# A change to a kernel

A Trainium2 kernel in Tile. Each change is traced through the code before it is run; then its result is given, and at the end why.

## The inputs

From the reference program:

~~~python
D_MODEL = 1024
BATCH = 1
SEQ = 1024
DEPTH = 2
N_EVEN = (DEPTH + 1) // 2
N_ODD = DEPTH // 2
DN_ALPHA = (2.0 * DEPTH) ** 0.25
DN_BETA = (8.0 * DEPTH) ** -0.25
RNN_WIDTH = D_MODEL // 2
RNN_HEADS = 8
RNN_HEAD_DIM = RNN_WIDTH // RNN_HEADS
CONV_WIDTH = 4
RG_C = 8.0
MLA_HEADS = 8
MLA_NOPE = 64
MLA_ROPE = 32
MLA_V = 64
MLA_Q_RANK = D_MODEL // 4
MLA_KV_RANK = D_MODEL // 8
MLA_WIDTH = MLA_HEADS * MLA_V
ROPE_THETA = 10000.0
Q_BLOCK = 128
AB_WIDTH = RNN_WIDTH + MLA_WIDTH
AB_IN = RNN_WIDTH + AB_WIDTH + MLA_Q_RANK + MLA_KV_RANK + MLA_ROPE
SSD_INNER = 2 * D_MODEL
SSD_HEAD_DIM = 64
SSD_HEADS = SSD_INNER // SSD_HEAD_DIM
SSD_GROUPS = 4
SSD_STATE = 128
SSD_CHUNK = 128
SSD_CONV_DIM = SSD_INNER + 2 * SSD_GROUPS * SSD_STATE
SSD_IN = SSD_INNER + SSD_CONV_DIM + SSD_HEADS
DEPTH_2 = 1
HEAD_DIM = 64
W_CONV = D_MODEL // 2
W_ATTN = D_MODEL - W_CONV
N_CONV_GROUPS = W_CONV // HEAD_DIM
N_ATTN_HEADS = W_ATTN // HEAD_DIM
CONV_K = 3
D_FF = 4 * D_MODEL
def setup_inputs(seed=0):
    out = dict(first_inputs(seed))
    for name, value in second_inputs(seed + 1).items():
        if name != "x":
            out[name + "_2"] = value
    return out
def setup_inputs(seed=0):
    import zlib
    import numpy as np
    out = dict(_drawn_inputs(seed))
    spreads = {}
    factors = {'ab_gate_a_b': 8.0,
     'ab_gate_x_b': 8.0,
     'mla_q_norm': 8.0,
     'mla_kv_norm': 8.0,
     'ssd_conv_b': 3.063,
     'g_ple_2': 39.678,
     'ab_conv_b': 2.729}
    for name, (base, spread) in spreads.items():
        noise = np.random.default_rng([zlib.crc32(name.encode()), seed]).standard_normal(out[name].shape)
        drawn = base * np.exp(spread * noise) if base else spread * noise
        out[name] = __import__('jax').numpy.asarray(drawn.astype(out[name].dtype))
    for name, factor in factors.items():
        out[name] = (out[name] * factor).astype(out[name].dtype)
    return out
~~~

## The kernel

This version passes the check below. Parts that the changes do not touch are left out, as marked.

~~~python
import math
from contextlib import ExitStack, contextmanager
import concourse.bass as bass
import concourse.tile as tile
from concourse import mybir
from concourse._compat import with_exitstack
F32 = mybir.dt.float32
F32R = mybir.dt.float32r
I32 = mybir.dt.int32
AF = mybir.ActivationFunctionType
A = mybir.AluOpType
AX = mybir.AxisListType
PSUM = bass.MemoryType.PSUM
T = 1024
D = 1024
# ... lines 16 to 22 stand in the diff
INV_FREQ = [
    1.0, 0.5623413324356079, 0.3162277638912201, 0.17782793939113617,
    0.10000000149011612, 0.05623412877321243, 0.0316227748990059, 0.017782794311642647,
# ... lines 26 to 29 left out
_VN = [("conv_w", 16), ("conv_b", 4), ("ga_b", 4), ("gx_b", 4), ("lam", 4), ("qn", 2), ("kvn", 1),
       ("ln1_g", 8), ("ln1_b", 8), ("sconv_w", 96), ("sconv_b", 24), ("dt_b", 1), ("a_log", 1),
# ... lines 32 to 38 left out
class K:
    def __init__(self, ctx, tc, d, taps, stop):
        self.tc, self.nc, self.d = tc, tc.nc, d
        self.ctx = ctx
        self.taps, self.stop = taps, stop
        nc = self.nc
        self.cp = ctx.enter_context(tc.tile_pool(name="cp", bufs=1))
        self.wp = ctx.enter_context(tc.tile_pool(name="wp", bufs=3))
# ... lines 47 to 59 stand in the diff
            self.ap = pool("ap")
            self.pp = pool("pp", space=PSUM)
            yield
    def v(self, name, i=0, n=1):
        o, _ = VEC[name]
        return self.vec[:, o + i:o + i + n]
    def mark(self, s):
        MARKS.append((s, self.uid))
    def nm(self, s):
        self.uid += 1
        return f"{s}_{self.uid}"
    def tap(self, name, ap):
        if name in self.taps:
            self.nc.sync.dma_start(self.taps[name], ap)
    def P(self, nm, w=T):
        return self.ap.tile([128, w], F32, tag="P", bufs=self.ns, name=self.nm(nm))
    def R(self, nm):
        return self.ap.tile([128, T], F32R, tag="P", bufs=self.ns, name=self.nm(nm))
    def g(self):
        return self.pp.tile([128, T], F32, tag="g", bufs=2, name=self.nm("g"))
    def t1(self):
        return self.pp.tile([128, HN], F32, tag="t", bufs=self.nt, name=self.nm("t"))
    def u1(self):
        return self.pp.tile([128, HN], F32, tag="u", bufs=4 - self.nt - self.npv, name=self.nm("u"))
    @staticmethod
    def hs(t):
        return [t[:, 0:HN], t[:, HN:T]]
    def prs(self, hi, lo):
        return self.hs(hi), self.hs(lo)
# ... lines 89 to 98 left out
    def X(self):
        return [self.prs(hi, lo) for hi, lo in zip(self.XH, self.XL)]
    def weights(self, ap, kt):
        nc = self.nc
        out = []
        for c in range(0, kt, 4):
            n = min(4, kt - c) * 128
            raw = self.wp.tile([128, HN], F32, tag="wr", bufs=3, name=self.nm("wr"))
            hi = self.wp.tile([128, HN], F32R, tag="wh", bufs=3, name=self.nm("wh"))
            lo = self.wp.tile([128, HN], F32R, tag="wl", bufs=3, name=self.nm("wl"))
# ... lines 109 to 114 left out
    def mm3(self, ps, w, a, start, stop):
        nc = self.nc
        nc.tensor.matmul(ps, w[0], a[0], start=start, stop=False)
        nc.tensor.matmul(ps, w[0], a[1], start=False, stop=False)
        nc.tensor.matmul(ps, w[1], a[0], start=False, stop=stop)
# ... lines 120 to 123 left out
    def gemm_full(self, ap, act, kt=None):
        w = self.weights(ap, kt or len(act))
        ps = self.g()
        self.gemm2(ps, w, act)
        return ps
    def halves(self, ws, act):
        out = [self.P("hv") for w in ws]
        for n in range(2):
            for o, w in zip(out, ws):
                ps = self.t1()
                self.gemm(ps, self.weights(w, len(act)), act, n)
                self.nc.scalar.copy(o[:, n * HN:n * HN + HN], ps)
        return out
    def gemm2(self, ps, w, act):
        kt = len(w)
        for k in range(kt):
            for n in range(2):
                s = slice(n * HN, n * HN + HN)
                self.mm3(ps[:, s], w[k], (act[k][0][n], act[k][1][n]), k == 0, k == kt - 1)
    def lo(self, eng, out, src, hi):
        eng.tensor_tensor(out, src, hi.bitcast(F32), op=A.subtract)
    def consts(self):
        nc, cp, d = self.nc, self.cp, self.d
        self.ident = cp.tile([128, 128], F32, name="ident")
# ... lines 148 to 157 stand in the diff
        nc, n = self.nc, out.shape[0]
        nc.scalar.preload_act_table_set("natural_log_exp_and_others")
        nc.scalar.activation(out, ps, AF.Ln, scale=scale, bias=self.eps_ap(eps)[:n])
        nc.scalar.activation(out, out, AF.Exp, scale=-0.5, bias=self.eps_ap(math.log(times))[:n] if times != 1.0 else 0.0)
    def eps_ap(self, eps):
        if not hasattr(self, "_eps"):
            self._eps = {}
        if eps not in self._eps:
            t = self.cp.tile([128, 1], F32, name=self.nm("eps"))
# ... lines 167 to 169 left out
    def rope_tables(self):
        nc = self.nc
        R = slice(64, 128)
        pi = self.ap.tile([128, T], I32, tag="P", bufs=self.ns, name="pos_i")
# ... lines 174 to 177 left out
        nc.vector.tensor_copy(ang[R], pi[R])
        nc.vector.tensor_scalar(ang[R], ang[R], fc[R, 0:1], None, op0=A.mult)
        kk = self.P("kk")
        nc.vector.tensor_scalar(kk[R], ang[R], 0.15915494309189535, 12582912.0, op0=A.mult, op1=A.add)
        nc.vector.tensor_scalar(kk[R], kk[R], -12582912.0, None, op0=A.add)
        c1 = 6.28125
        r1 = 2 * math.pi - c1
        c2 = math.floor(r1 * 2 ** 17) / 2 ** 17
        c3 = r1 - c2
        for c in (c1, c2, c3):
            nc.vector.scalar_tensor_tensor(ang[R], kk[R], -c, ang[R], op0=A.mult, op1=A.add)
        nc.vector.tensor_scalar(ang[R], ang[R], math.pi - 1e-6, -math.pi + 1e-6, op0=A.min, op1=A.max)
        cs = self.cs = self.P("cs")
        nc.vector.scalar_tensor_tensor(ang[64:96], ang[64:96], -1.0, ang[64:96], op0=A.mult, op1=A.max)
        hp = self.ph.tile([128, 1], F32, name="hp")
# ... lines 193 to 260 stand in the diff
        hb = self.ph.tile([128, 8], F32, name="half_b")
        nc.vector.tensor_scalar(hb[:, 0:4], v("ga_b", 0, 4), 0.5, None, op0=A.mult)
        nc.vector.tensor_scalar(hb[:, 4:8], v("gx_b", 0, 4), 0.5, None, op0=A.mult)
        sp = self.ph.tile([128, 16], F32, name="sp")
# ... lines 265 to 268 left out
        nc.vector.tensor_tensor(sp[:, 0:4], sp[:, 0:4], sp[:, 8:12], op=A.add)
# ... lines 270 to 272 left out
        wgh, wgl = R("wgh"), R("wgl")
        nc.sync.dma_start(wg, self.d["w_gate"])
        nc.scalar.copy(wgh, wg)
        self.lo(nc.gpsimd, wgl, wg, wgh)
        ys, st = [], {}
        def conv(i):
            ps = self.gemm_full(wi[4 + i], X)
            xb = P("xb")
            nc.scalar.copy(xb, ps)
            xc = P("xc")
            nc.scalar.activation(xc, ps, AF.Identity, scale=v("conv_w", 12 + i), bias=v("conv_b", i))
            for k in range(3):
                s = 3 - k
                nc.vector.scalar_tensor_tensor(xc[:, s:], xb[:, :T - s], v("conv_w", 4 * k + i), xc[:, s:], op0=A.mult, op1=A.add)
            xch, xcl = R("xch"), R("xcl")
            nc.scalar.copy(xch, xc)
            self.lo(nc.gpsimd, xcl, xc, xch)
            st[i] = xc, xch, xcl
        def rec(i):
            xc, xch, xcl = st.pop(i)
            tg = [P("ta"), P("ti")]
            for j in range(2):
                c = (j * 4 + i) * 128
                w = [(wgh[:, c:c + 128], wgl[:, c:c + 128])]
                for n in range(2):
                    ps = self.t1()
                    self.gemm(ps, w, [self.prs(xch, xcl)], n)
                    nc.scalar.activation(tg[j][:, n * HN:n * HN + HN], ps, AF.Tanh, scale=0.5, bias=hb[:, 4 * j + i:4 * j + i + 1])
            ta, ti = tg
            nc.vector.scalar_tensor_tensor(ti, ti, 1.0, xc, op0=A.add, op1=A.mult)
            u, e = P("u"), P("e")
            nc.scalar.activation(u, ta, AF.Tanh, scale=sp[:, 4 + i:5 + i], bias=sp[:, 4 + i:5 + i])
            nc.scalar.activation(e, ta, AF.Exp, scale=sp[:, 8 + i:9 + i], bias=sp[:, 8 + i:9 + i])
            nc.vector.tensor_scalar(e, e, 0.5, 0.5, op0=A.mult, op1=A.add)
            nc.vector.scalar_tensor_tensor(ta, u, 1.0, e, op0=A.add, op1=A.mult)
            nc.vector.scalar_tensor_tensor(e, ta, 2.0, e, op0=A.subtract, op1=A.mult)
            nc.vector.scalar_tensor_tensor(ta, u, 1.0, e, op0=A.subtract, op1=A.mult)
# ... lines 310 to 324 stand in the diff
            ps = self.t1()
            for p in range(4):
                nc.tensor.transpose(ps[:, p * 128:p * 128 + 128], vf[p][:, kt * 128:kt * 128 + 128], self.ident)
            o = dst[kt].rearrange("p (h c d) -> p h c d", h=8, c=2)
            s = ps.rearrange("p (h d) -> p h d", h=8)
            nc.scalar.copy(o[:, :, 0, :], s)
            self.lo(nc.vector, o[:, :, 1, :], s, o[:, :, 0, :])
    def av(self, h, sb, Pn, V, PT, out):
        nc = self.nc
        if sb % 2 == 0:
            self.pv = self.u1() if not self.npv else self.pp.tile([128, HN], F32, tag="pv", bufs=self.npv, name=self.nm("pv"))
        pv = self.pv[:, sb % 2 * 256:sb % 2 * 256 + 256]
        nk = 2 * sb + 2
        for k0 in range(0, nk, 2):
            ps = self.t1()
            th, tl = PT[self.pt_i // 2 % 2]
            o = self.pt_i % 2 * HN
            self.pt_i += 1
            last = k0 + 2 == nk
            for j in range(2):
                for qi in range(2):
                    if last and j == 1 and qi == 0:
                        continue
                    c = j * 256 + qi * 128
                    nc.tensor.transpose(ps[:, c:c + 128], Pn[qi][:, (k0 + j) * 128:(k0 + j) * 128 + 128], self.ident)
            for x in [slice(0, 256), slice(384, 512)] if last else [slice(0, 512)]:
                y = slice(o + x.start, o + x.stop)
                nc.scalar.copy(th[:, y], ps[:, x])
                self.lo(nc.vector, tl[:, y], ps[:, x], th[:, y])
            for j in range(2):
                kt = k0 + j
                w = V[kt][:, h * 128:h * 128 + 128]
                c0 = 128 if kt == nk - 1 else 0
                s = slice(o + j * 256 + c0, o + j * 256 + 256)
                nc.tensor.matmul(pv[:, c0:256], w, th[:, s], start=kt == 0, stop=False)
                nc.tensor.matmul(pv[:, c0:256], w, tl[:, s], start=False, stop=kt == nk - 1)
        if sb % 2:
# ... lines 362 to 398 stand in the diff
            out = self.pair("pn", sb)
            for i, p_ in zip((2 * sb, 2 * sb + 1), out):
                W = 128 * (i + 1)
                ps = self.spsum(OPT['SA'], W)
                q = (qh[:, i * 128:i * 128 + 128], ql[:, i * 128:i * 128 + 128])
                for c in range(0, W, HN):
                    e = min(W, c + HN)
# ... lines 406 to 412 stand in the diff
                nc.scalar.activation(p_, ps[:, :W], AF.Exp, bias=m, accum_out=r)
                nc.vector.reciprocal(r, r)
                nc.gpsimd.tensor_tensor(p_, p_, r.to_broadcast([128, W]), op=A.mult)
# ... lines 416 to 440 stand in the diff
        ps = ps or self.t1()
        self.gemm(ps, w, act, n)
        nc.sync.dma_start(t[m][n], res[m * 128:m * 128 + 128, n * HN:n * HN + HN])
        nc.vector.scalar_tensor_tensor(t[m][n], t[m][n], alpha, ps, op0=A.mult, op1=A.add)
        if acc is not None:
            if m == 1:
                nc.vector.tensor_tensor(acc, t[0][n], t[1][n], op=A.add)
            elif m:
# ... lines 449 to 465 stand in the diff
        nc.tensor.matmul(ps, self.ones, a2, start=True, stop=True)
        self.rstd_from(a2, ps, 1.0 / D, 1e-5)
        for m in range(8):
            nc.vector.tensor_tensor(t[m][n], t[m][n], a2, op=A.mult)
            nc.scalar.activation(t[m][n], t[m][n], AF.Identity, scale=v(gname, m), bias=v(bname, m))
    def split_x(self, n, t):
        nc = self.nc
        s = slice(n * HN, n * HN + HN)
# ... lines 474 to 505 stand in the diff
        wi = d["wb_in"]
        mask01 = self.ph.tile([128, 128], F32, name="mask01")
        nc.sync.dma_start(mask01, d["mask01"])
        reset = P("reset")
        nc.sync.dma_start(reset[0:32], d["reset"])
        hw = self.ph.tile([128, 120], F32, name="hw")
        o = VEC["sconv_w"][0]
        nc.vector.tensor_scalar(hw, self.vec[:, o:o + 120], 0.5, None, op0=A.mult)
        first = self.halves([wi[m] for m in range(OPT['FB'])], X)
        ps = first.pop(0)
        H = slice(0, 32)
        dt, e, cs = P("dt"), P("e"), P("cs")
# ... lines 518 to 526 left out
        nc.vector.tensor_tensor_scan(cs[H], reset[H], e[H], 0.0, op0=A.mult, op1=A.add)
# ... lines 528 to 535 left out
        for j, src in enumerate((dt, w2, cs)):
# ... lines 537 to 615 left out
        def stage1(u, cpair):
# ... lines 617 to 654 left out
            for c in range(2):
# ... lines 656 to 661 left out
                hn = self.ph.tile([128, 256], F32, tag="hs", bufs=2, name=self.nm("hs"))
# ... lines 663 to 670 left out
                hl = self.ph.tile([128, 256], F32R, tag="hl", bufs=4, name=self.nm("hl"))
# ... lines 672 to 675 left out
        def stage2(u, cpair):
# ... lines 677 to 684 left out
            for c in range(2):
                if prev[c]:
                    hh, hl = prev[c]
# ... lines 688 to 723 left out
            sq = et
# ... lines 725 to 748 left out
        fill = {}
# ... lines 750 to 767 left out
        for j, (u, c) in enumerate(steps):
            last = c == 3 and u % 2
# ... lines 770 to 797 left out
    def finish_b(self):
# ... lines 799 to 801 left out
        for n in range(2):
# ... lines 803 to 805 left out
            for k in range(12, 16):
# ... lines 807 to 809 left out
                hi, lo = self.XH[k - 12][:, s], self.XL[k - 12][:, s]
                nc.scalar.copy(hi, y)
                self.lo(nc.gpsimd, lo, y, hi)
                if n == 0:
                    act.append(self.prs(self.XH[k - 12], self.XL[k - 12]))
        for n in range(2):
            s = slice(n * HN, n * HN + HN)
            acc = self.h("acc")
            for m in range(8):
                self.out_part(n, m, [self.d["wb_out"][i][:, 1024:2048] for i in range(8)], act, self.x1p, t, 1.0, acc)
            self.layernorm(n, t, acc, "ln2_g", "ln2_b")
            for m in range(8):
                nc.sync.dma_start(self.x2d[m * 128:m * 128 + 128, s], t[m][n])
                if f"x2_{m}" in self.taps:
                    nc.sync.dma_start(self.taps[f"x2_{m}"][:, s], t[m][n])
            self.rms_split(n, t, "g_mix")
    def rms_split(self, n, t, gname):
        nc, v = self.nc, self.v
# ... lines 828 to 845 stand in the diff
        nc.tensor.matmul(ps, self.ones, a2, start=True, stop=True)
        self.rstd_from(a2, ps, 1.0 / D, 1e-6)
        return a2
    def group_norm(self, y, gname):
        nc, v = self.nc, self.v
        ps = self.u1()
        for p in range(4):
            sq = self.h("sq")
            nc.scalar.activation(sq, y[p], AF.Square)
            nc.tensor.matmul(ps[0:8], self.sel[:, 8 * p:8 * p + 8], sq, start=p == 0, stop=p == 3)
        r = self.h("r8")
        self.rstd_from(r[0:8], ps[0:8], 1.0 / 64, 1e-6)
        for p in range(4):
            ps = self.u1()
            nc.tensor.matmul(ps, self.selT[:, 128 * p:128 * p + 128], r[0:8], start=True, stop=True)
            nc.vector.scalar_tensor_tensor(y[p], y[p], v(gname, p), ps, op0=A.mult, op1=A.mult)
    def split_h(self, y):
        hi, lo = self.h("hh", F32R), self.h("hl", F32R)
        self.nc.scalar.copy(hi, y)
        self.lo(self.nc.gpsimd, lo, y, hi)
        return hi, lo
# ... lines 867 to 871 left out
    def project_c(self):
        nc, v, P, R, d = self.nc, self.v, self.P, self.R, self.d
        X = self.X()
        wi = d["wc_in"]
# ... lines 876 to 896 left out
        vf = []
# ... lines 898 to 908 left out
        self.qkd = [[self.dp.tile([512, T], F32, name=f"{x}{y}d") for y in "hl"] for x in "qk"]
        for p in range(4):
            for x in range(2):
                ps = self.gemm_full(wi[16 + 4 * x + p], X)
                hi, lo = R("qh"), R("ql")
# ... lines 914 to 918 left out
    def attend_c(self):
        nc, v, P, R, d = self.nc, self.v, self.P, self.R, self.d
# ... lines 921 to 927 left out
        V = self.XH
        PT = [(self.XL[0], self.XL[1]), (self.XL[2], self.XL[3])]
        self.pt_i = 0
        kl = self.ph.tile([128, T], F32R, name="kl")
        y, st = {}, {}
        t = [[None, None] for m in range(8)]
        rows = lambda h: (slice(64 * (h % 2), 64 * (h % 2) + 64), slice(64 - 64 * (h % 2), 128 - 64 * (h % 2)))
        def load(half, h):
            a, b = rows(h)
            r = slice(64 * h, 64 * h + 64)
            qst, khh = self.XL[4 + h % 2], self.XL[6 + h % 2]
            (qh, ql), (kh, klo) = self.qkd
            q, k = slice(half * HN, half * HN + HN), slice(0, half * HN + HN)
            for dst, src, c in ((qst[a], qh, q), (khh[a], kh, k), (khh[b], kh, k), (qst[b], ql, q), (kl[a], klo, k)):
                nc.sync.dma_start(dst[:, c].bitcast(F32), src[r, c])
        def scores(h, sb):
# ... lines 944 to 946 left out
            for i, sg, kp in zip((2 * sb, 2 * sb + 1), out, self.pair("kp", sb)):
                W = 128 * (i + 1)
                ps = self.spsum(OPT['SC'], W)
                qc = slice(i * 128, i * 128 + 128)
                for c in range(0, W, HN):
                    e = min(W, c + HN)
                    last = e == W
# ... lines 954 to 966 left out
        def finish(h, sb):
            pr, j = divmod(h, 2)
            half = sb // 2
            if (half, pr) not in y:
                y[half, pr] = self.h("y")
            self.av(h, sb, st.pop((h, sb)), V, PT, y[half, pr][64 * j:64 * j + 64])
        act = [None] * 8
        def conv_act(n):
            for i in range(4):
                x = self.h("cv")
                nc.sync.dma_start(x, self.cvd[i * 128:i * 128 + 128, n * HN:n * HN + HN])
                hi, lo = self.split_h(x)
                act[i] = ([hi] * 2, [lo] * 2)
        def attn_act(n):
            ys = [y[n, p] for p in range(4)]
            self.group_norm(ys, "g_attn")
            for i in range(4):
                hi, lo = self.split_h(ys[i])
                act[4 + i] = ([hi] * 2, [lo] * 2)
# ... lines 986 to 1021 stand in the diff
        nch = 8
        def up(c):
            new = lambda nm: self.hs(self.R(nm)) if c % 2 else [self.h(nm, F32R), self.h(nm, F32R)]
            hid = [(new("hh"), new("hl")) for j in range(4)]
            def evac(j, halves, ps, q):
                nc.scalar.activation(q, ps, AF.Relu)
                nc.vector.scalar_tensor_tensor(q, ps, 0.0, q, op0=A.max, op1=A.mult)
                for i, n in enumerate(halves):
                    hi, lo = hid[j][0][n], hid[j][1][n]
                    nc.scalar.copy(hi, q[:, i * HN:i * HN + HN])
                    self.lo(nc.gpsimd, lo, q[:, i * HN:i * HN + HN], hi)
# ... lines 1033 to 1061 left out
    def phase_e(self, t, out):
        nc, v, P, R, d = self.nc, self.v, self.P, self.R, self.d
        X = self.X()
        p = []
        for k in range(2):
            raw, hi, lo = P("p"), R("ph"), R("pl")
# ... lines 1068 to 1071 left out
        for n in range(2):
            s = slice(n * HN, n * HN + HN)
            for m in range(8):
                w = self.weights(d["w_pg"][m], 8)
                w2 = self.weights(d["w_pp"][m], 2)
                pg, pp = self.t1(), self.g()[:, :HN]
                self.gemm(pg, w, X, n)
# ... lines 1079 to 1082 left out
                nc.vector.tensor_tensor(t[m][n], t[m][n], sg, op=A.add)
            r = self.rms(n, t)
            for m in range(8):
                nc.vector.tensor_tensor(t[m][n], t[m][n], r, op=A.mult)
# ... lines 1087 to 1096 stand in the diff
            self.phase_b()
            self.mark("ssd")
            self.finish_b()
# ... lines 1100 to 1106 stand in the diff
            self.mark("mlp")
            self.phase_e(t, out)
        self.mark("ple")
def _cols(a):
    return a.reshape(-1, 128).T
# ... lines 1112 to 1114 left out
def _layout(i):
# ... lines 1116 to 1119 left out
    o["xT"] = a["x"][0].T
    o["pos"] = a["positions"].astype(np.int32).reshape(1, T)
    w = a["ab_w_in"][0]
    x_rnn, gate, c_q, c_kv, k_r = np.split(w, [512, 1536, 1792, 1920], axis=1)
# ... lines 1124 to 1193 left out
def tile_kernel(ctx, tc, d, out, taps=None):
# ... lines 1195 to 1208 left out
~~~

## The check

Each version is built for the chip and then run in the instruction-level simulator with its race detector on. The run must end, and the outputs must be finite and agree with the reference within bounds. A version can fail by a data race, a semaphore race, a deadlock, NaN or inf, wrong values, a read of memory that it has not written, or a refusal by the build. The simulator fills memory that was never written with NaN and refuses most reads of bytes that still belong to an earlier tile. Tile gives a tile its slot at its first write; tiles of one tag take their slots in the order in which the code first writes them, while other ready work may be reordered; a deadlock over slots is found when the kernel is built. The race detector takes semaphore waits and drains, with what follows from them, as order. Queue order serves between TensorE's matmuls and transposes, except in the row-tile case below; on another engine it does not order a compute instruction's write after an earlier compute instruction's read, whatever the distance. It also counts as data races, when nothing orders them, two engines on one PSUM bank and 32-partition quadrant, reads included; two matmuls from different row tiles of one tiling mode into one bank and quadrant; and two Pool instructions in which different Q7 cores both read or both write the same 16 partitions, the cores being counted from each operand's start partition. A wait on an engine's compute instruction covers its earlier compute instructions. Most reads of SBUF or PSUM bytes last written under another tensor's name are refused, padding included.

## Change 1, to the kernel above

~~~diff
--- before.py
+++ after.py
@@ -16,7 +16,7 @@
 HN = 512
 NEG = -1.0e30
 MARKS = []
-OPT = dict(DA=3, DC=3, NA=25, NB=23, HB=7, SA='t', SC='g', FB=4, NP=11, NH=34, TA=3, TC=3)
+OPT = dict(c1=0, DA=3, DC=3, NA=29, PA=8, HA=34,  NB=23, HB=7, SA='g', SC='g', FB=4, NP=11, NH=34, TA=3, TC=3)
 ALPHA = 2.0 ** 0.5
 MLA_SCALE = 96.0 ** -0.5
 SB_SCALE = 64.0 ** -0.5
@@ -47,13 +47,12 @@
         self.dp = ctx.enter_context(tc.tile_pool(name="dp", bufs=1, space=bass.MemoryType.DRAM))
         cp = self.cp
         self.vec = cp.tile([128, NVEC], F32, name="vec")
-        nc.sync.dma_start(self.vec, d["vec"])
         self.XH = [cp.tile([128, T], F32R, name=f"XH{k}") for k in range(8)]
         self.XL = [cp.tile([128, T], F32R, name=f"XL{k}") for k in range(8)]
         self.uid = 0
     @contextmanager
-    def phase(self, ns, nh, nt=2, npv=0):
-        self.ns, self.nh, self.nt, self.npv = ns, nh, nt, npv
+    def phase(self, ns, nh, nt=2, npv=0, tmp_p=False):
+        self.ns, self.nh, self.nt, self.npv, self.tmp_p = ns, nh, nt, npv, tmp_p
         with ExitStack() as c:
             pool = lambda nm, **kw: c.enter_context(self.tc.tile_pool(name=self.nm(nm), bufs=1, reuse_waits="tile", **kw))
             self.ph = pool("ph")
@@ -148,10 +147,6 @@
         nc.sync.dma_start(self.ident, d["ident"])
         self.ident_r = cp.tile([128, 128], F32R, name="ident_r")
         nc.vector.tensor_copy(self.ident_r, self.ident)
-        m = self.P("m_raw")
-        nc.sync.dma_start(m[:, :128], d["mask_le"])
-        self.mask_le = self.ph.tile([128, 128], F32R, name="mask_le")
-        nc.vector.tensor_copy(self.mask_le, m[:, :128])
         self.ones = cp.tile([128, 128], F32, name="ones")
         nc.vector.memset(self.ones, 1.0)
     def rstd_from(self, out, ps, scale, eps, times=1.0):
@@ -193,68 +188,130 @@
         nc.vector.memset(hp, math.pi / 2)
         nc.scalar.activation(cs[64:96], ang[64:96], AF.Sin, scale=-1.0, bias=hp[64:96])
         nc.scalar.activation(cs[96:128], ang[96:128], AF.Sin, scale=fc[96:128, 1:2])
-    def phase_a(self):
-        nc, v, P, R = self.nc, self.v, self.P, self.R
-        X = self.X()
-        for k in range(8):
+    def start(self, wi):
+        nc, P, R = self.nc, self.P, self.R
+        ps = [self.hs(self.g()), self.hs(self.g()), [self.t1(), self.t1()], [self.u1(), self.u1()]]
+        w = [(P("wr"), R("wh"), R("wl")) for m in range(4)]
+        def wload(m, c):
+            s = slice(c * HN, c * HN + HN)
+            raw, hi, lo = (x[:, s] for x in w[m])
+            nc.sync.dma_start(raw, wi[m][:, s])
+            nc.scalar.copy(hi, raw)
+            self.lo(nc.gpsimd, lo, raw, hi)
+        def xload(k):
             raw = P("xr")
             nc.sync.dma_start(raw, self.d["xT"][k * 128:k * 128 + 128, :])
             nc.scalar.copy(self.XH[k], raw)
             self.lo(nc.vector, self.XL[k], raw, self.XH[k])
+        wload(0, 0)
+        xload(0)
+        for m in range(1, 4):
+            wload(m, 0)
+        for k in range(1, 4):
+            xload(k)
+        for m in range(4):
+            wload(m, 1)
+        for k in range(4, 8):
+            xload(k)
+        X = self.X()
+        for k in range(8):
+            c = slice(k * 128, k * 128 + 128)
+            for m in range(4):
+                for n in range(2):
+                    self.mm3(ps[m][n], (w[m][1][:, c], w[m][2][:, c]), (X[k][0][n], X[k][1][n]), k == 0, k == 7)
+        return ps
+    def phase_a(self):
+        nc, v, P, R, d = self.nc, self.v, self.P, self.R, self.d
+        wi = d["wa_in"]
+        ps = self.start(wi)
+        X = self.X()
+        nc.sync.dma_start(self.vec, d["vec"])
         self.consts()
         self.rope_tables()
         cq = [(R("cqh"), R("cql")) for i in range(2)]
         ckv = (R("ckvh"), R("ckvl"))
-        RQ = self.ap.tile([128, T], F32, tag="P", bufs=self.ns, name="RQ")
-        RKV = self.ap.tile([128, T], F32, tag="P", bufs=self.ns, name="RKV")
-        wi = self.d["wa_in"]
-        def normed(ms, outs, gname, rst, inv_n, times=1.0):
+        RQ, RKV = P("RQ"), P("RKV")
+        def evac(src, outs, gname):
             acc = None
-            for i, m in enumerate(ms):
-                ps = self.gemm_full(wi[m], X)
+            for i, p in enumerate(src):
                 hi, lo = outs[i]
-                nc.scalar.mul(hi, ps, v(gname, i))
-                nc.vector.scalar_tensor_tensor(lo, ps, v(gname, i), hi.bitcast(F32), op0=A.mult, op1=A.subtract)
                 sq = P("sq")
-                nc.scalar.activation(sq, ps, AF.Square)
+                for n in range(2):
+                    s = slice(n * HN, n * HN + HN)
+                    nc.scalar.mul(hi[:, s], p[n], v(gname, i))
+                    nc.vector.scalar_tensor_tensor(lo[:, s], p[n], v(gname, i), hi[:, s].bitcast(F32), op0=A.mult, op1=A.subtract)
+                    nc.scalar.activation(sq[:, s], p[n], AF.Square)
                 if acc is not None:
                     nc.vector.tensor_tensor(sq, sq, acc, op=A.add)
                 acc = sq
-            ps = self.g()
+            return acc
+        def norm(acc, rst, inv_n, times=1.0):
             for n in range(2):
                 s = slice(n * HN, n * HN + HN)
-                nc.tensor.matmul(ps[:, s], self.ones, acc[:, s], start=True, stop=True)
-            self.rstd_from(rst, ps, inv_n, 1e-6, times)
-        normed([0, 1], cq, "qn", RQ, 1.0 / 256, MLA_SCALE)
-        normed([2], [ckv], "kvn", RKV, 1.0 / 128)
-        KH = [R("KH") for i in range(2)]
-        KL = [R("KL") for i in range(2)]
-        ps = self.gemm_full(wi[3], X)
-        kr = P("kr")
-        nc.vector.tensor_tensor(kr[64:128], ps[64:128], self.cs[64:128], op=A.mult)
+                ps = self.t1()
+                nc.tensor.matmul(ps, self.ones, acc[:, s], start=True, stop=True)
+                self.rstd_from(rst[:, s], ps, inv_n, 1e-6, times)
+        sq, skv = evac(ps[:2], cq, "qn"), evac(ps[2:3], [ckv], "kvn")
+        norm(sq, RQ, 1.0 / 256, MLA_SCALE)
+        norm(skv, RKV, 1.0 / 128)
+        kr, krh, krl = P("kr"), R("krh"), R("krl")
+        for n in range(2):
+            s = slice(n * HN, n * HN + HN)
+            nc.vector.tensor_tensor(kr[64:128, s], ps[3][n][64:128], self.cs[64:128, s], op=A.mult)
         nc.vector.tensor_tensor(kr[64:96], kr[64:96], kr[96:128], op=A.add)
-        for i in range(2):
-            for r in (slice(64, 96), slice(96, 128)):
-                nc.scalar.copy(KH[i][r], kr[64:96])
-                self.lo(nc.vector, KL[i][r], kr[64:96], KH[i][r])
+        nc.scalar.copy(krh[64:96], kr[64:96])
+        self.lo(nc.vector, krl[64:96], kr[64:96], krh[64:96])
+        self.krd = [self.dp.tile([32, T], F32, name=f"kr{y}d") for y in "hl"]
+        for dst, src in zip(self.krd, (krh, krl)):
+            nc.sync.dma_start(dst, src[64:96].bitcast(F32))
         nc.vector.tensor_tensor(RQ[64:128], RQ[64:128], self.cs[64:128], op=A.mult)
-        y, last = self.rglru(X)
+        conv, rec, ys = self.rglru(X)
+        conv(0)
+        if OPT["c1"]:
+            conv(1)
+        kvp = [self.prs(*ckv)]
+        vf = []
+        for p in range(4):
+            ps = self.gemm_full(d["wv"][p], kvp)
+            t = P("vf")
+            nc.vector.tensor_tensor(t, ps, RKV, op=A.mult)
+            vf.append(t)
+        self.qd = [self.dp.tile([1024, T], F32, name=f"q{y}d") for y in "hl"]
+        self.kd = [self.dp.tile([512, T], F32, name=f"k{y}d") for y in "hl"]
+        def spill(ps, f, dst, k):
+            x, hi, lo = P("x"), R("hi"), R("lo")
+            nc.vector.tensor_tensor(x, ps, f, op=A.mult)
+            nc.scalar.copy(hi, x)
+            self.lo(nc.vector if k % 2 else nc.gpsimd, lo, x, hi)
+            for a, b in zip(dst, (hi, lo)):
+                nc.sync.dma_start(a[k * 128:k * 128 + 128, :], b.bitcast(F32))
+        cqp = [self.prs(*c) for c in cq]
+        for h in range(8):
+            if h % 2 == 0:
+                spill(self.gemm_full(d["wk"][h // 2], kvp), RKV, self.kd, h // 2)
+            spill(self.gemm_full(d["wuq"][h], cqp), RQ, self.qd, h)
+        if not OPT["c1"]:
+            conv(1)
+        conv(2)
+        rec(0)
+        conv(3)
+        rec(1)
         self.ya = self.dp.tile([512, T], F32, name="ya")
         self.gd = self.dp.tile([512, T], F32, name="gd")
         for i in [4, 5, 6, 7, 0, 1, 2, 3]:
-            if i == 6:
-                last()
+            if i in (5, 7):
+                rec(2 + i // 7)
             ps = self.gemm_full(wi[8 + i], X)
             tg = P("tg")
             nc.scalar.activation(tg, ps, AF.Tanh, scale=0.5)
             nc.vector.scalar_tensor_tensor(tg, tg, 1.0, ps, op0=A.add, op1=A.mult)
             if i < 4:
-                nc.vector.scalar_tensor_tensor(y[i], y[i], 0.5, tg, op0=A.mult, op1=A.mult)
-                nc.sync.dma_start(self.ya[i * 128:i * 128 + 128, :], y[i])
+                y = ys[i]
+                nc.vector.scalar_tensor_tensor(y, y, 0.5, tg, op0=A.mult, op1=A.mult)
+                nc.sync.dma_start(self.ya[i * 128:i * 128 + 128, :], y)
             else:
                 nc.sync.dma_start(self.gd[i * 128 - 512:i * 128 - 384, :], tg)
-        self.mark("proj_a")
-        return self.mla(cq, ckv, RQ, RKV, KH, KL)
+        self.transposed_v(vf, self.XH)
     def rglru(self, X):
         nc, v, P, R, cp = self.nc, self.v, self.P, self.R, self.cp
         wi = self.d["wa_in"]
@@ -310,15 +367,9 @@
             nc.scalar.activation(u, u, AF.Sqrt)
             nc.vector.tensor_tensor(u, u, e, op=A.mult)
             nc.vector.scalar_tensor_tensor(u, u, -1.0, ti, op0=A.mult, op1=A.mult)
-            y = P("yr")
-            nc.vector.tensor_tensor_scan(y, ta, u, 0.0, op0=A.mult, op1=A.add)
-            self.tap(f"y_rnn{i}", y)
-            ys.append(y)
-        for i in range(4):
-            conv(i)
-            if i:
-                rec(i - 1)
-        return ys, lambda: rec(3)
+            nc.vector.tensor_tensor_scan(ti, ta, u, 0.0, op0=A.mult, op1=A.add)
+            ys.append(ti)
+        return conv, rec, ys
     def transposed_v(self, vf, dst):
         nc = self.nc
         for kt in range(8):
@@ -362,37 +413,29 @@
             tmp = self.ph.tile([64, HN], F32, tag="av", bufs=2, name=self.nm("avt"))
             nc.scalar.copy(tmp, self.pv[64:128])
             nc.vector.tensor_tensor(out, self.pv[0:64], tmp, op=A.add)
-    def mla(self, cq, ckv, RQ, RKV, KH, KL):
-        nc, P, cp = self.nc, self.P, self.cp
+    def attend_a(self):
+        nc, P, d = self.nc, self.P, self.d
         V = self.XH
         PT = [(self.XL[0], self.XL[1]), (self.XL[2], self.XL[3])]
+        self.pt_i = 0
+        m = P("m_raw")
+        nc.sync.dma_start(m[:, :128], d["mask_le"])
+        mask_le = self.ph.tile([128, 128], F32R, name="mask_le")
+        nc.vector.tensor_copy(mask_le, m[:, :128])
         QH, QL = self.XL[4:6], self.XL[6:8]
-        self.pt_i = 0
-        vf = []
-        for p in range(4):
-            ps = self.gemm_full(self.d["wv"][p], [self.prs(*ckv)])
-            t = P("vf")
-            nc.vector.tensor_tensor(t, ps, RKV, op=A.mult)
-            vf.append(t)
-        self.transposed_v(vf, V)
-        ys, kfs, st = [], {}, {}
-        def qk(h):
-            pr, j = divmod(h, 2)
+        KH, KL = [[self.ph.tile([128, T], F32R, name=f"K{y}{i}") for i in range(2)] for y in "HL"]
+        for b in range(2):
+            for r in (slice(64, 96), slice(96, 128)):
+                for dst, src in zip((KH[b], KL[b]), self.krd):
+                    nc.sync.dma_start(dst[r].bitcast(F32), src)
+        y, st = {}, {}
+        t = [[None, None] for m in range(8)]
+        def load(half, h):
             b = h % 2
-            if j == 0:
-                ps = self.gemm_full(self.d["wk"][pr], [self.prs(*ckv)])
-                kfs[pr] = P("kf")
-                nc.vector.tensor_tensor(kfs[pr], ps, RKV, op=A.mult)
-                ys.append(P("s_t"))
-            kf = kfs[pr]
-            ps = self.gemm_full(self.d["wuq"][h], [self.prs(*c) for c in cq])
-            qf = P("qf")
-            nc.vector.tensor_tensor(qf, ps, RQ, op=A.mult)
-            qh, ql, kh, kl = QH[b], QL[b], KH[b], KL[b]
-            nc.scalar.copy(qh, qf)
-            self.lo(nc.gpsimd, ql, qf, qh)
-            nc.scalar.copy(kh[0:64], kf[64 * j:64 * j + 64])
-            self.lo(nc.vector if j else nc.gpsimd, kl[0:64], kf[64 * j:64 * j + 64], kh[0:64])
+            q, k = slice(half * HN, half * HN + HN), slice(0, half * HN + HN)
+            for x in range(2):
+                nc.sync.dma_start((QH, QL)[x][b][:, q].bitcast(F32), self.qd[x][h * 128:h * 128 + 128, q])
+                nc.sync.dma_start((KH, KL)[x][b][0:64, k].bitcast(F32), self.kd[x][h * 64:h * 64 + 64, k])
         def scores(h, sb):
             b = h % 2
             qh, ql, kh, kl = QH[b], QL[b], KH[b], KL[b]
@@ -406,7 +449,7 @@
                     last = e == W
                     self.mm3(ps[:, c:e], q, (kh[:, c:e], kl[:, c:e]), True, not last)
                     if last:
-                        nc.tensor.matmul(ps[:, W - 128:W], self.ident_r, self.mask_le, start=False, stop=True)
+                        nc.tensor.matmul(ps[:, W - 128:W], self.ident_r, mask_le, start=False, stop=True)
                 s_ = self.ph.tile([128, 2], F32, tag="st", bufs=8, name=self.nm("st"))
                 m, r = s_[:, 0:1], s_[:, 1:2]
                 nc.vector.reduce_max(m, ps[:, :W], axis=AX.X, negate=True)
@@ -416,25 +459,40 @@
             st[h, sb] = out
         def finish(h, sb):
             pr, j = divmod(h, 2)
-            y = ys[pr]
-            self.av(h, sb, st.pop((h, sb)), V, PT, y[64 * j:64 * j + 64, sb // 2 * HN:sb // 2 * HN + HN])
-            if j == 1 and sb == 3:
-                gate = P("gate")
-                nc.sync.dma_start(gate, self.gd[pr * 128:pr * 128 + 128, :])
-                nc.vector.scalar_tensor_tensor(y, y, 0.5, gate, op0=A.mult, op1=A.mult)
-        qk(0)
-        todo = []
-        for h in range(8):
-            for sb in range(4):
-                scores(h, sb)
-                if sb == 1 and h < 7:
-                    qk(h + 1)
-                todo.append((h, sb))
-                if len(todo) > OPT['DA']:
-                    finish(*todo.pop(0))
-        for x in todo:
-            finish(*x)
-        return ys
+            half = sb // 2
+            if (half, pr) not in y:
+                y[half, pr] = self.h("y")
+            self.av(h, sb, st.pop((h, sb)), V, PT, y[half, pr][64 * j:64 * j + 64])
+        act = [None] * 8
+        def rnn_act(n):
+            for i in range(4):
+                x = self.h("ya")
+                nc.sync.dma_start(x, self.ya[i * 128:i * 128 + 128, n * HN:n * HN + HN])
+                hi, lo = self.split_h(x)
+                act[i] = ([hi] * 2, [lo] * 2)
+        def attn_act(n):
+            for i in range(4):
+                x, g = y[n, i], self.h("gt")
+                nc.sync.dma_start(g, self.gd[i * 128:i * 128 + 128, n * HN:n * HN + HN])
+                nc.vector.scalar_tensor_tensor(x, x, 0.5, g, op0=A.mult, op1=A.mult)
+                hi, lo = self.split_h(x)
+                act[4 + i] = ([hi] * 2, [lo] * 2)
+        accs = []
+        def out_m(n, m):
+            t[m][n] = self.h("t")
+            if m == 0:
+                accs.append(self.h("acc"))
+            self.out_part(n, m, d["wa_out"], act, d["xT"], t, ALPHA, accs[n], ps=self.u1() if n == 0 else self.t1())
+        self.attend(load, scores, finish, rnn_act, attn_act, out_m, OPT['DA'])
+        self.x1d = self.dp.tile([D, T], F32, name="x1d")
+        for n in range(2):
+            s = slice(n * HN, n * HN + HN)
+            self.layernorm(n, t, accs[n], "ln1_g", "ln1_b")
+            self.split_x(n, t)
+            for m in range(8):
+                nc.sync.dma_start(self.x1d[m * 128:m * 128 + 128, s], t[m][n])
+                if f"x1_{m}" in self.taps:
+                    nc.sync.dma_start(self.taps[f"x1_{m}"][:, s], t[m][n])
     def out_part(self, n, m, wd, act, res, t, alpha, acc=None, ps=None):
         nc = self.nc
         w = self.weights(wd[m], len(act))
@@ -449,17 +507,19 @@
                 nc.vector.tensor_tensor(acc, acc, t[m][n], op=A.add)
     def h(self, nm, dt=F32):
         return self.ap.tile([128, HN], dt, tag="H", bufs=self.nh, name=self.nm(nm))
+    def tmp(self, nm):
+        return self.P(nm)[:, :HN] if self.tmp_p else self.h(nm)
     def layernorm(self, n, t, acc, gname, bname):
         nc, v = self.nc, self.v
         ps = self.u1()
         nc.tensor.matmul(ps, self.ones, acc, start=True, stop=True)
-        a2 = self.h("a2")
+        a2 = self.tmp("a2")
         for m in range(8):
             nc.vector.scalar_tensor_tensor(t[m][n], ps, -1.0 / D, t[m][n], op0=A.mult, op1=A.add)
             if m == 0:
                 nc.scalar.activation(a2, t[m][n], AF.Square)
             else:
-                sq = self.h("sq")
+                sq = self.tmp("sq")
                 nc.scalar.activation(sq, t[m][n], AF.Square)
                 nc.vector.tensor_tensor(a2, a2, sq, op=A.add)
         ps = self.u1()
@@ -474,32 +534,6 @@
         for m in range(8):
             nc.scalar.copy(self.XH[m][:, s], t[m][n])
             self.lo(nc.vector, self.XL[m][:, s], t[m][n], self.XH[m][:, s])
-    def finish_a(self, y):
-        nc = self.nc
-        act = []
-        for i in range(8):
-            if i < 4:
-                x = self.P("yr")
-                nc.sync.dma_start(x, self.ya[i * 128:i * 128 + 128, :])
-            else:
-                x = y[i - 4]
-            yh, yl = (self.R("yh"), self.R("yl")) if i < 4 else (self.XH[i], self.XL[i])
-            nc.scalar.copy(yh, x)
-            self.lo(nc.vector if i >= 4 else nc.gpsimd, yl, x, yh)
-            act.append(self.prs(yh, yl))
-        self.x1d = self.dp.tile([D, T], F32, name="x1d")
-        t = [self.hs(self.P("t")) for m in range(8)]
-        for n in range(2):
-            s = slice(n * HN, n * HN + HN)
-            acc = self.h("acc")
-            for m in range(8):
-                self.out_part(n, m, self.d["wa_out"], act, self.d["xT"], t, ALPHA, acc)
-            self.layernorm(n, t, acc, "ln1_g", "ln1_b")
-            self.split_x(n, t)
-            for m in range(8):
-                nc.sync.dma_start(self.x1d[m * 128:m * 128 + 128, s], t[m][n])
-                if f"x1_{m}" in self.taps:
-                    nc.sync.dma_start(self.taps[f"x1_{m}"][:, s], t[m][n])
     def phase_b(self):
         nc, v, P, R, cp, d = self.nc, self.v, self.P, self.R, self.cp, self.d
         X = self.X()
@@ -828,18 +862,18 @@
         s = slice(n * HN, n * HN + HN)
         r = self.rms(n, t)
         for m in range(8):
-            x = self.h("x")
+            x = self.tmp("x")
             nc.vector.tensor_tensor(x, t[m][n], r, op=A.mult)
             nc.scalar.mul(self.XH[m][:, s], x, v(gname, m))
             nc.vector.scalar_tensor_tensor(self.XL[m][:, s], x, v(gname, m), self.XH[m][:, s].bitcast(F32), op0=A.mult, op1=A.subtract)
     def rms(self, n, t):
         nc = self.nc
-        a2 = self.h("a2")
+        a2 = self.tmp("a2")
         for m in range(8):
             if m == 0:
                 nc.scalar.activation(a2, t[m][n], AF.Square)
             else:
-                sq = self.h("sq")
+                sq = self.tmp("sq")
                 nc.scalar.activation(sq, t[m][n], AF.Square)
                 nc.vector.tensor_tensor(a2, a2, sq, op=A.add)
         ps = self.u1()
@@ -986,36 +1020,35 @@
         def out_m(n, m):
             t[m][n] = self.h("t")
             self.out_part(n, m, d["wc_out"], act, self.x2d, t, 1.0, ps=self.u1() if n == 0 else self.t1())
-        seq = [(h, sb) for half in range(2) for h in range(8) for sb in (2 * half, 2 * half + 1)]
-        todo = []
-        fill = [lambda m=m: out_m(0, m) for m in range(8)]
-        load(0, 0)
-        for i, (h, sb) in enumerate(seq):
-            scores(h, sb)
-            if sb % 2 == 0 and i + 2 < len(seq):
-                h2, sb2 = seq[i + 2]
-                load(sb2 // 2, h2)
-            todo.append((h, sb))
-            if len(todo) > OPT['DC']:
-                x = todo.pop(0)
-                finish(*x)
-                if x == (5, 1):
-                    conv_act(0)
-                if x == (7, 1):
-                    attn_act(0)
-                elif x[1] > 1 and fill and (x[1] == 3 or OPT.get("ff")):
-                    fill.pop(0)()
-        for x in todo:
-            finish(*x)
-        for f in fill:
-            f()
-        conv_act(1)
-        attn_act(1)
-        for m in range(8):
-            out_m(1, m)
+        self.attend(load, scores, finish, conv_act, attn_act, out_m, OPT['DC'])
         for n in range(2):
             self.rms_split(n, t, "g_mlp")
         return t
+    def attend(self, load, scores, finish, act0, act1, out_m, dist):
+        seq = [(h, sb) for half in range(2) for h in range(8) for sb in (2 * half, 2 * half + 1)]
+        todo, m = [], 0
+        load(0, 0)
+        for i, x in enumerate(seq + [None] * dist):
+            if x:
+                scores(*x)
+                todo.append(x)
+                if x[1] % 2 == 0 and i + 2 < len(seq):
+                    load(seq[i + 2][1] // 2, seq[i + 2][0])
+            if i < dist:
+                continue
+            x = todo.pop(0)
+            finish(*x)
+            if x == (5, 1):
+                act0(0)
+            elif x == (7, 1):
+                act1(0)
+            elif x[1] == 3 and m < 8:
+                out_m(0, m)
+                m += 1
+        act0(1)
+        act1(1)
+        for m in range(8):
+            out_m(1, m)
     def phase_d(self, t):
         nc, d, P = self.nc, self.d, self.P
         X = self.X()
@@ -1087,10 +1120,11 @@
                 nc.scalar.mul(t[m][n], t[m][n], v("g_fin", m))
                 nc.sync.dma_start(out[m * 128:m * 128 + 128, s], t[m][n])
     def run(self, out):
-        with self.phase(OPT['NA'], 7, OPT.get('TA',2), OPT.get('VA',0)):
-            y = self.phase_a()
-            self.mark("mla")
-            self.finish_a(y)
+        with self.phase(OPT['NA'], 0):
+            self.phase_a()
+        self.mark("proj_a")
+        with self.phase(OPT['PA'], OPT['HA'], OPT['TA'], 0, OPT.get('tp', True)):
+            self.attend_a()
         self.mark("out_a")
         self.x2d = self.dp.tile([D, T], F32, name="x2d")
         with self.phase(OPT['NB'], OPT['HB']):
@@ -1100,7 +1134,7 @@
             self.mark("out_b")
             self.project_c()
         self.mark("proj_c")
-        with self.phase(OPT['NP'], OPT['NH'], OPT.get('TC',2), OPT.get('VC',0)):
+        with self.phase(OPT['NP'], OPT['NH'], OPT.get('TC',2), OPT.get('VC',0), OPT.get('tp', True)):
             t = self.attend_c()
             self.mark("attn_c")
             self.phase_d(t)
~~~

### Trace

**1. Hunks.**
- `OPT`: `NA` 25→29, new `PA=8`, `HA=34`, `c1=0`, `SA` 't'→'g'.
- `__init__`: the `vec` load moves into `phase_a`.
- `phase`: new flag `tmp_p`.
- `consts`: `mask_le` moves to `attend_a`.
- `start`/`phase_a`: four projections accumulate at once in PSUM tags g, g, t, u; q, k and rope key spill to DRAM `qd`, `kd`, `krd`; V goes to `XH`.
- `rglru`: the scan writes `ti` and the closures are returned.
- `attend_a`: reloads q and k; `KH`/`KL` sit in `ph`; uses tag H; output projection and layernorm.
- `tmp`, `layernorm`, `rms`, `rms_split`: temporaries come from tag P when `tmp_p` is set.
- `finish_a` is removed and a shared `attend` added.
- `run`: phase A is split in two.

**2. PSUM in `start`.** `phase(29, 0)` gives nt=2, so u has 2 buffers. Banks: g 2×2, t 2, u 2, total 8. Each `ps[m][n]` is its own bank, opened by `start=True` at k=0. Does `norm` find a t slot? `skv = evac(ps[2:3], ...)` reads both t tiles first, so the four `t1()` calls rotate. In `evac`, ScalarE `mul`, VectorE `lo` and ScalarE `Square` touch one bank. The old `normed` had that pattern on one tile, and the scheduler serialises same-bank pairs of engines within a tensor. `vec` is loaded before the first `v(gname, i)` read.

**3. P slots in phase A (29).** `start` holds 8 long-lived `wh`/`wl` tiles. It also holds 4 `wr` tiles until `wload(m, 1)` finishes, and up to 8 `xr`: at most 20. In code order, rope, `cq` 4, `ckv` 2, `RQ`, `RKV`, `sq` 3 and `kr` 3 come after the matmuls, the last readers of the weights. At the spills the live tiles are `cq` 4, `ckv` 2, `RQ`, `RKV`, `wgh`, `wgl`, conv(0) 3, `vf` 4 and spill 3, which is 20. At `rec(1)`: `vf` 4, `wgh`/`wgl` 2, conv 1–3 nine, `ys[0]`, and `ta`, `ti`, `u`, `e`, again 20. No cycle forms.

**4. SBUF in phase A.** `XH`/`XL` 64 KiB, `wp` 9×2 = 18 KiB, P 29×4 = 116 KiB: 198 KiB plus small tiles. The old phase had P 100 + H 14 = 114 KiB, plus `av` 4 KiB and `mask_le` in `ph`. Those two now leave, so the total does not grow. Later phases with P 92 + H 14 are unchanged.

**5. SBUF in attention A.** P 8×4 = 32, H 34×2 = 68, `KH`/`KL` 16, `av` 4, `mask_le` 0.5: about 120.5 KiB. The passing phase C has P 44 + H 68 + `kl` 4 + `av` 4 = 120 KiB plus its mask, selectors and other small tiles. With the 82 KiB base that is about 202.5 KiB plus `vec` and the `cp` constants. `NVEC` and the body of `pair` are left out, so the byte total cannot be formed. It lands within about 2 KiB of a phase that fits.

**6. The rope key.** Consider `nc.vector.tensor_tensor(kr[64:96], kr[64:96], kr[96:128], op=A.add)`. It is an unchanged context line, and so is its legality. `krh[64:96]` and `krl[64:96]` are written, and only those rows are spilled to `krd` [32, T]. In `attend_a`, rows 64:96 and 96:128 of all four K tiles are loaded over all T columns, which matches the old duplication. `RQ[64:128] *= cs` precedes the spills. The new `lo` has both inputs at partition 64.

**7. Scan in place of `y`.** `tensor_tensor_scan(ti, ta, u, ...)` has inputs `ta` and `u`. `ti` was last read by the preceding VectorE op, and that dependency is tracked on the tile. `if i in (5, 7): rec(2 + i // 7)` gives rec(2) at i=5 and rec(3) at i=7. `ys` fills in order 0..3 before i=0. `st[2]` and `st[3]` exist from `conv(2)` and `conv(3)`. `transposed_v` overwrites `XH` after the last X matmul.

**8. Spill and load indices.** `kd` block h//2 holds rows 128·pr..; `load` reads `h*64:h*64+64`, which equals the old `kf[64*j:...]` of pair h//2. `qd` rows are `h*128`. For half 0, q columns are 0:512 and k columns 0:512; sb=0,1 gives i=0..3 and W≤512, all loaded. For half 1, q columns are 512:1024 and k columns 0:1024; i=4..7. Every read is covered. The f32 bitcast DMA into F32R tiles needs no cast; both sides are float32.

**9. Buffer reuse in `attend`.** At i=0, `scores(0,0)` is followed by `load(0,1)` into b=1. At i=2, `scores(1,0)` is followed by `load(0,2)` into b=0, after `scores(0,1)` at i=1. At i=14, (7,0) loads seq[16]=(0,2), i.e. half 1, head 0, b=0, last used at i=13. At i=30, `i + 2 < 32` fails. `finish` reads only `st`, `V` and `PT`, so overwriting q and k is safe.

**10. Pops.** The loop runs 35 trips and pops from i=3, giving 32 pops in order. (5,1) triggers `act0(0)` and (7,1) triggers `act1(0)`, after all half-0 `y` halves are written. The eight (h,3) pops give `out_m(0, 0..7)`. `accs[0]` is appended at m=0 and first written at m=1. For phase C this reproduces the old fill order; the last two fills move into the tail of the loop. Does `out_m` clash with `pv`? u has 4−3 = 1 buffer. `self.pv` is taken at sb=2 and released by `finish(h,3)`, and `out_m` follows, before the next sb=2. No overlap.

**11. PSUM and P in attention A.** g 4 banks, t 3, u 1: 8. `spsum` is left out; 'g' is the value phase C uses. `pair` is left out too. If it draws on P, four steps are in flight at `scores`. At two tiles each that is exactly 8 = `PA`. Step i+4 needs the slots that `finish(i)` releases, and `finish(i)` is traced at trip i+3, earlier in order. `m_raw` is released after its copy. The count fits with no margin.

**12. H slots in A (34).** At `act1(0)`: `act` 16 tiles, `y` 4 draining, and a transient `gt`. During half 1: `act` 16, `y[1,*]` 4, `t[*][0]` 8, `acc` 1, which is 29. After `out_m(0,7)` the old `act` tiles are released, leaving `y` 4 + `t` 8 + `acc` 1 = 13. `act0(1)` adds 8, and `act1(1)` adds 8 while freeing `y`: 25. `out_m(1, ·)` adds 8 `t` and `acc`: 16 + 16 + 2 = 34. That is exactly `HA`; `accs[0]` stays live until layernorm. The layernorm temporaries go to P through `tmp`, where the score tiles are gone by then. `y` tiles are released after `split_h` reads them, so the peak of 34 is reachable without a cycle.

**13. `tmp` in other phases.** Phase B leaves `tmp_p` False, so `h` is used as before. In phases C–E, `a2`, `sq` and `x` take P slots, 11 in all, at most about three at a time. At `rms_split` after attention, no score tile is live. In `phase_e`, `p` holds 4 `ph`/`pl` tiles, which leaves room. Only `[:, :HN]` is written and read.

**14. Removed `finish_a`.** `split_x(n)` overwrites `XH`/`XL` after all attention reads of V, PT and q are traced; these are tile-tracked write-after-read dependencies. `x1d`, `ya` and `gd` are DRAM tiles written before their reads. The scaling `0.5*gate` and `ALPHA` are kept, and the `act` order is rnn 0..3, attention 4..7, as before.

**15. Forecast.** No certain fault appears in the printed lines. The riskiest new access is the reload into `KH[b][0:64, k]`, closed by the `load` slices of step 8 and the order of step 9. The remaining risks are the exact-fit counts of H (34) and P (8), which would show as a deadlock, and the SBUF total near the limit. The version is expected to pass.

Verdict before the run: it passes the check (chance of passing: 66 in 100).

### Result

The version passed the check.

## Why change 1 passed

A near version deadlocked:

~~~text
DeadlockException: Deadlock detected!
Tile t_40_385 (needed by I-386, InstMatmult from kernel.py::247) is waiting for a slot of tag 't' of pool 'pp_3' (bufs=2); all of that tag's slots are held by t_6_91, t_7_92.
Tile wh_94_656 (needed by I-659, InstTensorCopy from kernel.py::109) is waiting for a slot of tag 'wh' of pool 'wp' (bufs=3); all of that tag's slots are held by wh_79_611, wh_84_626, wh_89_641.
Tile wr_112_722 (needed by I-725, InstDMACopy from kernel.py::108) is waiting for a slot of tag 'wr' of pool 'wp' (bufs=3); all of that tag's slots are held by wr_105_695, wr_93_655, wr_98_674.
[cut]
~~~

From that version to this one (the hunks that bear on the fault; 10 others are left out):

~~~diff
--- before.py
+++ after.py
@@ -226,8 +226,11 @@
         ps = self.start(wi)
         X = self.X()
+        nc.sync.dma_start(self.vec, d["vec"])
+        self.consts()
+        self.rope_tables()
         cq = [(R("cqh"), R("cql")) for i in range(2)]
         ckv = (R("ckvh"), R("ckvl"))
         RQ, RKV = P("RQ"), P("RKV")
-        def normed(src, outs, gname, rst, inv_n, times=1.0):
+        def evac(src, outs, gname):
             acc = None
             for i, p in enumerate(src):
@@ -242,4 +245,6 @@
                     nc.vector.tensor_tensor(sq, sq, acc, op=A.add)
                 acc = sq
+            return acc
+        def norm(acc, rst, inv_n, times=1.0):
             for n in range(2):
                 s = slice(n * HN, n * HN + HN)
@@ -247,9 +252,7 @@
                 nc.tensor.matmul(ps, self.ones, acc[:, s], start=True, stop=True)
                 self.rstd_from(rst[:, s], ps, inv_n, 1e-6, times)
-        nc.sync.dma_start(self.vec, d["vec"])
-        self.consts()
-        normed(ps[:2], cq, "qn", RQ, 1.0 / 256, MLA_SCALE)
-        normed(ps[2:3], [ckv], "kvn", RKV, 1.0 / 128)
-        self.rope_tables()
+        sq, skv = evac(ps[:2], cq, "qn"), evac(ps[2:3], [ckv], "kvn")
+        norm(sq, RQ, 1.0 / 256, MLA_SCALE)
+        norm(skv, RKV, 1.0 / 128)
         kr, krh, krl = P("kr"), R("krh"), R("krl")
         for n in range(2):
~~~

The tightest place is the PSUM tag 't' in phase A. `self.phase(OPT['NA'], 0)` leaves nt=2, and `start` fills both slots with `[self.t1(), self.t1()]`, which is `ps[2]`. Those two tiles keep their slots until their last reader has run. The line that keeps it right is `sq, skv = evac(ps[:2], cq, "qn"), evac(ps[2:3], [ckv], "kvn")`: every read of `ps[2]` is written before the first `ps = self.t1()` in `norm`.

The near version called `normed(ps[:2], ...)` first, and its ones-matmul asked for a third 't' tile before `normed(ps[2:3], ...)` read the two held ones. The message names this: t_40_385, needed by the matmul I-386, waits while t_6_91 and t_7_92 hold both slots. The rest of the cycle is cut from the message. The code closes it: each read of `ps[2]` writes `ckvh`, `ckvl` or `sq`, all of tag P, and tiles of one tag are first written in code order. In the near version they come after `RQ`, also of tag P, whose first write in `rstd_from` depends on that matmul. The 'wh' and 'wr' lines are likely downstream, since TensorE cannot consume weights.

The rule comes from the code and the message: a tag with bufs=2 gives a third tile a slot only after a holder is released. The build found the deadlock, so no program reached a chip. The passing version on a chip: not run.

The trace in hindsight. The forecast was right. Step 2 decided it, by asking whether `norm` finds a t slot and quoting `evac(ps[2:3], ...)`.

The counts of step 3 stand. At the spills the listed tiles sum to 20, and `cs` is rightly absent, since its last reader is the scaling of `RQ[64:128]`. At `rec(1)`, "conv 1–3 nine … again 20" also sums to 20. 

Steps 5, 11 and 13 rested on left-out lines: `NVEC`, `pair`, `spsum`, parts of `phase_e`. The pass settles, for the build and simulator, the SBUF fit and that `HA=34` and `PA=8` are enough; it does not show that they are the smallest counts that work.

To carry over. When a change opens several PSUM accumulations at once and fills every slot of a tag, find the next tile of that tag and check that all reads of a holder are written before that tile's first matmul.
